# A change to a kernel

A Trainium2 kernel in raw Bass for eight cores. Each change is traced through the code before it is run; then its result is given, and at the end why.

## The inputs

From the reference program:

~~~python
D_MODEL = 1024
BATCH = 1
SEQ = 512
DEPTH = 1
CHUNK = 64
MIX_W = D_MODEL
GLA_HEADS = 4
GLA_DV = MIX_W // 2 // GLA_HEADS
GLA_DK = GLA_DV // 2
GLA_QK_W = GLA_HEADS * GLA_DK
GLA_V_W = GLA_HEADS * GLA_DV
GLA_RANK = 16
GLA_GATE_NORM = 16.0
ATT_HEADS = 8
ATT_DH = (MIX_W - GLA_V_W) // ATT_HEADS
ATT_W = ATT_HEADS * ATT_DH
BAND_CHUNKS = 8
BAND = (BAND_CHUNKS + 1) * CHUNK
REL_CLIP = 128
PEER_HEADS = 8
N_KEYS = 128
N_EXPERTS = N_KEYS * N_KEYS
PEER_DK = 256
PEER_TOPK = 16
PEER_BLOCK = 128
PLE_DIM = 256
RMS_EPS = 1e-6
SPLIT_SIZES = (GLA_QK_W, GLA_QK_W, GLA_V_W, GLA_RANK, GLA_V_W, ATT_W, ATT_W, ATT_W)
SPLIT_POINTS = tuple(int(v) for v in np.cumsum(SPLIT_SIZES)[:-1])
IN_W = sum(SPLIT_SIZES)
kernel_name = 'hybrid_gla_bandattn_peer_ple'
_drawn_inputs = setup_inputs
def setup_inputs(seed: int = 0) -> dict:
    key = jax.random.key(seed)
    ks = jax.random.split(key, 20)
    nrm = jax.random.normal
    D = D_MODEL
    return {
        'x': nrm(ks[0], (BATCH, SEQ, D), jnp.float32),
        'p': nrm(ks[1], (DEPTH, BATCH, SEQ, PLE_DIM), jnp.float32),
        'norm_mix': 1.0 + 0.02 * nrm(ks[2], (DEPTH, D), jnp.float32),
        'w_in': nrm(ks[3], (DEPTH, D, IN_W), jnp.float32) * D ** -0.5,
        'gla_gate_w2': nrm(ks[4], (DEPTH, GLA_RANK, GLA_QK_W), jnp.float32) * GLA_RANK ** -0.5,
        'gla_gate_b': 0.1 * nrm(ks[5], (DEPTH, GLA_QK_W), jnp.float32),
        'gla_head_norm': 1.0 + 0.02 * nrm(ks[6], (DEPTH, GLA_DV), jnp.float32),
        'rel_bias': 0.1 * nrm(ks[7], (DEPTH, ATT_HEADS, 2 * REL_CLIP + 1), jnp.float32),
        'w_out': nrm(ks[8], (DEPTH, MIX_W, D), jnp.float32) * MIX_W ** -0.5,
        'norm_ffn': 1.0 + 0.02 * nrm(ks[9], (DEPTH, D), jnp.float32),
        'peer_wq': nrm(ks[10], (DEPTH, D, PEER_HEADS * PEER_DK), jnp.float32) * D ** -0.5,
        'peer_subkeys': nrm(ks[11], (DEPTH, PEER_HEADS, 2, N_KEYS, PEER_DK // 2), jnp.float32) * (PEER_DK // 2) ** -0.5,
        'peer_u': nrm(ks[12], (DEPTH, N_EXPERTS, D), jnp.float32) * D ** -0.5,
        'peer_v': nrm(ks[13], (DEPTH, N_EXPERTS, D), jnp.float32) * PEER_HEADS ** -0.5,
        'norm_ple': 1.0 + 0.02 * nrm(ks[14], (DEPTH, D), jnp.float32),
        'w_ple_gate': nrm(ks[15], (DEPTH, D, D), jnp.float32) * D ** -0.5,
        'w_ple': nrm(ks[16], (DEPTH, PLE_DIM, D), jnp.float32) * PLE_DIM ** -0.5,
        'final_norm': 1.0 + 0.02 * nrm(ks[17], (D,), jnp.float32),
    }
def setup_inputs(seed=0):
    import zlib
    import numpy as np
    out = dict(_drawn_inputs(seed))
    spreads = {}
    factors = {'gla_head_norm': 3.385,
     'rel_bias': 4.03,
     'norm_ple': 193.778,
     'final_norm': 23.755,
     'norm_ffn': 3.591}
    for name, (base, spread) in spreads.items():
        noise = np.random.default_rng([zlib.crc32(name.encode()), seed]).standard_normal(out[name].shape)
        drawn = base * np.exp(spread * noise) if base else spread * noise
        out[name] = __import__('jax').numpy.asarray(drawn.astype(out[name].dtype))
    for name, factor in factors.items():
        out[name] = (out[name] * factor).astype(out[name].dtype)
    return out
~~~

## The kernel

This version passes the check below. Parts that the changes do not touch are left out, as marked.

~~~python
import numpy as np
import concourse.bass as bass
from concourse import mybir
F32 = mybir.dt.float32
F32R = mybir.dt.float32r
I32 = mybir.dt.int32
U32 = mybir.dt.uint32
ALU = mybir.AluOpType
ACT = mybir.ActivationFunctionType
AX = mybir.AxisListType
P = 128
CORES = 8
SEQ, D = 512, 1024
NT, ND = SEQ // P, D // P
CHUNK = 64
OWN = SEQ - CHUNK
GLA_HEADS, GLA_DK, GLA_DV, RANK = 4, 64, 128, 16
QK_W, V_W = GLA_HEADS * GLA_DK, GLA_HEADS * GLA_DV
NP = GLA_HEADS // 2
ATT_HEADS, ATT_DH = 8, 64
ATT_W = ATT_HEADS * ATT_DH
HP = ATT_HEADS // 2
REL_CLIP = 128
NEAR = REL_CLIP + CHUNK
FAR = SEQ - NEAR
MID = CHUNK // 2
NEG = -1e30
EPS = 1e-6
GATE_NORM = 16.0
PH, NKEYS, TOPK, DK = 8, 128, 16, 128
N_EXPERTS = NKEYS * NKEYS
ROUNDS = PH // 2
PAIRS = ROUNDS * TOPK
PLE = 256
KE = PLE // P
LOWEST = -3.0e38
CAND = [(a, TOPK // (a + 1)) for a in range(TOPK)]
NCAND = sum(n for _, n in CAND)
UC = 256
U_GK, U_GQ, U_AK, U_AQ, U_GV, U_OG, U_AV = 0, 1, (2, 4), (3, 5), 6, 8, 10
U_OUT, U_WQ, U_GATE = 12, 16, 24
N_UNITS = 28
RAW, SPLIT = 4, 3
LAST = N_UNITS - 1
BY_POOL = {3, 7, 9, 11, 13, 15, 17, 18, 19, 20, 21, 23}
LENT, BY_SEQ = 14, range(U_WQ, U_WQ + 2)
BY_PARTS = U_WQ
BY_VALUES, BY_MIXED, BY_KEYS = range(U_WQ + 2, U_WQ + 4), range(U_GATE, U_GATE + 2), range(U_GATE + 2, U_GATE + 3)
G_MIX, G_FFN, G_PLE, G_FINAL = 0, ND, 2 * ND, 3 * ND
FOUND = TOPK // 2
RING, DIAGS, H_ROW = 6, 4, 3
PARTED = 2
PSUM_RING = 6
WARM = 4
class Banks:
    def __init__(self, nc, banks):
        self.banks = banks
        self.full = [nc.alloc_semaphore(f"bank_full{b}") for b in range(len(banks))]
        self.free = [nc.alloc_semaphore(f"bank_free{b}") for b in range(len(banks))]
        self.jobs, self.uses, self.next = {}, [0] * len(banks), 0
    def plan(self, names, ring):
        for name in names:
            b = self.next % ring
            self.jobs[name] = (b, self.uses[b])
            self.uses[b] += 1
            self.next = b + 1
    def all_read(self, b):
        return self.free[b], self.uses[b]
    def at(self, name):
        return self.banks[self.jobs[name][0]]
    def is_free(self, name):
        b, n = self.jobs[name]
        return self.free[b], n
    def is_full(self, name):
        b, n = self.jobs[name]
        return self.full[b], n + 1
    def was_read(self, name):
        b, n = self.jobs[name]
        return self.free[b], n + 1
    def made(self, name):
        return self.full[self.jobs[name][0]], 1
    def read(self, name):
        return self.free[self.jobs[name][0]], 1
class Chain:
    def __init__(self, eng, sem):
        self.eng, self.sem, self.n = eng, sem, 0
    def step(self, ins):
        self.n += 1
        ins.then_inc(self.sem, 1)
    def wait(self, n=None):
        self.eng.wait_ge(self.sem, self.n if n is None else n)
def build(nc, ins, out):
# ... lines 93 to 95 left out
    arena = nc.alloc_sbuf_tensor("arena", [P, (end - base - 64) // 4], F32)
    cursor = [base]
    def room(kib):
        at = cursor[0]
        cursor[0] += int(kib * 1024)
        assert cursor[0] <= end, cursor[0] - end
        return at
    def at(name, shape, offset, dt=F32):
        return nc.alloc_sbuf_tensor_at(name, shape, dt, offset=offset)
    def own(name, shape, dt=F32):
        n = 4
        for s in shape[1:]:
            n *= s
        return at(name, shape, room((n + 31) // 32 * 32 / 1024), dt)
    KB = 1024
    a = room(48)
    XH, XL = at("xg_t_high", [P, ND, SEQ], a, F32R), at("xg_t_low", [P, ND, SEQ], a + 16 * KB, F32R)
    XT, VG, VA = at("x_t", [P, ND, SEQ], a + 32 * KB), \
        at("gla_values", [P, NT, V_W], a + 32 * KB), at("att_values", [P, NT, ATT_W], a + 40 * KB)
    KH = at("att_k_high", [P, HP, SEQ], a + 40 * KB, F32R)
# ... lines 116 to 118 left out
    XR = [at(f"x_rows{t}", [P, D], b + (0, 4, 12, 16)[t] * KB) for t in range(NT)]
    KT, KL, PT = at("att_k_t", [P, HP, SEQ], b), at("att_k_low", [P, HP, SEQ], b, F32R), at("att_p_t", [P, HP, SEQ], b)
    KG, XF = at("gla_k_t", [P, NP, SEQ], b + 8 * KB), at("xf", [P, D], b + 8 * KB)
    OT = at("out_t", [P, ND, CHUNK], b + 8 * KB)
    L, AT = at("log_part", [P, NP, SEQ], b + 12 * KB), at("gla_scores_t", [P, GLA_HEADS, NT * CHUNK], b + 12 * KB)
    hit = at("hit", [P, FOUND, NCAND], b + 12 * KB)
    G = at("log_gates", [P, NP, SEQ], b + 16 * KB)
    HF, HG = at("h_final_t", [P, ND, CHUNK], b + 16 * KB), at("h_final_gained_t", [P, ND, CHUNK], b + 18 * KB)
    c = room(16)
    BIAS, keys_t = at("bias", [P, HP, SEQ], c), at("keys_t", [P, 2 * PH, NKEYS], c)
    S = at("att_scores", [P, HP, SEQ], c + 8 * KB)
    mask = at("valid", [P, SEQ], c + 8 * KB)
    GLR = at("glr_t", [P, SEQ], c + 10 * KB)
# ... lines 132 to 135 left out
    Z = [at(f"ple_gate{j}", [P, 2, CHUNK], c + (8 + j) * KB) for j in range(2)]
    value = at("ple_value_t", [P, ND, CHUNK], c + 12 * KB)
    XI, HS = at("x_own_t", [P, ND, CHUNK], c + 14 * KB), at("h_final_squares_t", [P, ND, CHUNK], c + 14 * KB)
# ... lines 139 to 160 left out
    M2 = own("mixed_split", [P, ND, 2 * CHUNK], F32R)
    HT = at("h_gained_t", [P, ND, CHUNK], cursor[0])
    RD = at("rstd_diag", [P, NT, P], cursor[0])
    MT = own("mixed_t", [P, ND, CHUNK])
    parted_at = cursor[0]
    RB = own("rstd_rows", [P, SEQ])
    QC = own("own_sums", [P, NP, 2, CHUNK])
    QG, Q2 = own("gla_q", [P, NP, CHUNK]), own("gla_q_scaled", [P, NP, 2, CHUNK])
    XO = own("x_own_gained_t", [P, ND, CHUNK])
    XI_IN = at("x_own_t_in", [P, ND, CHUNK], cursor[0])
    QL = at("att_q_low", [P, HP, P], cursor[0], F32R)
    QBD = own("att_q_blocks", [P, HP, P])
    rm_at = cursor[0]
    QH = at("att_q_high", [P, HP, P], rm_at, F32R)
# ... lines 175 to 178 left out
    SG, SQ = own("silu_gate", [P, QK_W]), own("gla_squares", [P, QK_W])
    R2 = [own("halves01", [P, 2 * UC]), at("halves23", [P, 2 * UC], silu_at)]
    R = [R2[j // 2][:, j % 2 * UC:(j % 2 + 1) * UC] for j in range(4)]
# ... lines 182 to 197 left out
    bank = [nc.alloc_psum_tensor(f"bank{j}", [P, SEQ], F32) for j in range(8)]
    acc = bank[PSUM_RING:]
    ps = Banks(nc, bank)
# ... lines 201 to 219 left out
    s_hi, s_gate_hi, s_lo_pool, s_lo_dve = sem("weights_high"), sem("gate_weights_high"), sem("weights_low_pool"), sem("weights_low_dve")
# ... lines 221 to 229 left out
    s_sq, s_mt, s_mh, s_m2 = sem("gla_squared"), sem("gla_out_steps"), sem("mixed_high"), sem("mixed_split_made")
# ... lines 231 to 235 left out
    s_dot, s_gelu, s_diag, s_val = sem("acts_made"), sem("gelu_made"), sem("diag_made"), sem("rows_added")
    s_acc_a, s_acc_d, s_ht = sem("experts_added_act"), sem("experts_added_dve"), sem("h_transposed")
    s_gm, s_hf, s_hs, s_hg = sem("ple_gated"), sem("h_final"), sem("h_final_squared"), \
        sem("h_final_gained")
    s_table, s_final, s_out, s_stored = sem("tables_in"), sem("final_rstd_made"), sem("out_made"), sem("out_stored")
    def low_done(n):
        mine = [k for k in range(n + 1) if (k in BY_POOL) == (n in BY_POOL)]
        return (s_lo_pool if n in BY_POOL else s_lo_dve), len(mine)
    def slot(n):
        for i, n0 in enumerate((LENT, LAST, *BY_SEQ)):
            if n == n0:
                return SPLIT + i
        return (n - 1 if n == LENT + 1 else n) % SPLIT
    places = (*BY_KEYS, *BY_VALUES, *BY_MIXED, LAST, BY_PARTS)
    in_ring = [n for n in range(N_UNITS) if n not in places]
    def raw_slot(n):
        return RAW + places.index(n) if n in places else in_ring.index(n) % RAW
    def raw_parts(n):
        if n == BY_PARTS:
            return [(slice(i * ND // 2, (i + 1) * ND // 2), raw[raw_slot(n)][i][:]) for i in range(2)]
        return [(slice(0, ND), raw[raw_slot(n)][:])]
    def before(n, where):
        return max((k for k in range(n) if where(k) == where(n)), default=None)
    def raw_ready(n):
        return s_raw[raw_slot(n)], 16 * len(raw_parts(n)) * sum(raw_slot(k) == raw_slot(n) for k in range(n + 1))
# ... lines 261 to 266 left out
    def buffer(k):
        o = parts.index("wo0")
        return k - o if o <= k < o + 6 else k % 2
    def was_folded(k):
        o = parts.index("wo0")
        return (s_hmade, (k - o) // 2 + 1) if o <= k < o + 4 else ps.is_full(folds[k])
    tok = [slice(t * P, (t + 1) * P) for t in range(NT)]
    with nc.Block() as block:
# ... lines 275 to 296 left out
            def x_t(d):
                sp.dma_start(XT[:, d, :], ins["x_t"][:, d * SEQ:(d + 1) * SEQ]).then_inc(s_xt[d], 16)
            def first(i):
                sp.dma_start(raw[0][:, 2 * i:2 * i + 2, :].rearrange("p k n -> p (k n)"),
                             ins["weights"][0, :, 2 * i * UC:2 * (i + 1) * UC]).then_inc(s_raw[0] if i == 3 else s_raw0[i], 16)
# ... lines 302 to 347 left out
        def _(pool):
            nc.gpsimd.memset(ident[:], 0.0).then_inc(s_const, 1)
            pool.wait_ge(s_const, 1)
            nc.gpsimd.affine_select(out=ident[:], in_=ident[:], compare_op=ALU.not_equal, fill=1.0, base=0,
                                    pattern=[[-1, P]], channel_multiplier=1).then_inc(s_const, 1)
            pool.wait_ge(s_const, 2)
            nc.gpsimd.affine_select(out=dup[:], in_=ident[:], compare_op=ALU.not_equal, fill=1.0, base=CHUNK,
                                    pattern=[[-1, P]], channel_multiplier=1).then_inc(s_const, 1)
            pool.wait_ge(s_const, 3)
            nc.gpsimd.affine_select(out=dup[:], in_=dup[:], compare_op=ALU.not_equal, fill=1.0, base=-CHUNK,
                                    pattern=[[-1, P]], channel_multiplier=1).then_inc(s_const, 1)
            nc.gpsimd.memset(causal_f[:], 1.0).then_inc(s_const, 1)
            pool.wait_ge(s_const, 5)
            nc.gpsimd.affine_select(out=causal_f[:], in_=causal_f[:], compare_op=ALU.is_ge, fill=0.0, base=CHUNK,
                                    pattern=[[1, CHUNK]], channel_multiplier=-1).then_inc(s_const, 1)
            nc.gpsimd.memset(QBD[:], 0.0).then_inc(s_const, 1)
            nc.gpsimd.iota(iota[:], [[1, NCAND]], base=0, channel_multiplier=0,
                           allow_small_or_imprecise_dtypes=True).then_inc(s_iota, 1)
            def low(n):
                pool.wait_ge(s_hi, n + 1)
                s = slot(n)
                nc.gpsimd.tensor_tensor(wl[s][:], raw[raw_slot(n)][:], wh[s][:].bitcast(F32), ALU.subtract)\
                    .then_inc(s_lo_pool, 1)
            pool.wait_ge(s_gain, 16)
            for d in range(ND):
                pool.wait_ge(s_xt[d], 16)
                nc.gpsimd.tensor_scalar(XO[:, d, :], XT[:, d, OWN:SEQ], gain_t[:, G_FFN + d:G_FFN + d + 1], None, ALU.mult)\
                    .then_inc(s_xo, 1)
            low(3)
            pool.wait_ge(s_bias, 48)
            for h in range(HP):
                nc.gpsimd.tensor_scalar(BIAS[:, h, 0:FAR], mask[:, 0:FAR], bias_far[:, h:h + 1], None, ALU.add)\
                    .then_inc(s_biased, 1)
                nc.gpsimd.tensor_tensor(BIAS[:, h, FAR:SEQ], BIAS[:, h, FAR:SEQ], mask[:, FAR:SEQ], ALU.add)\
                    .then_inc(s_biased, 1)
            for n in sorted(BY_POOL):
                if U_AK[1] < n < U_WQ + 2:
                    low(n)
            pool.wait_ge(s_xi, 16)
            pool.wait_ge(*ps.is_full("wo2"))
            nc.gpsimd.tensor_copy(XI[:], XI_IN[:]).then_inc(s_xi_moved, 1)
            low(U_WQ + 2)
            for j in range(PAIRS):
                if j == 0:
                    pool.wait_ge(*ps.is_full(("wq", 0, 1)))
                if j < 3 or j % FOUND == 0:
                    pool.wait_ge(s_idx, j + 1 if j < 2 else j // FOUND * FOUND + FOUND)
                if j == H_ROW:
                    pool.wait_ge(s_h0_used, 1)
                    for g in range(2):
                        pool.wait_ge(*ps.was_read(f"gain{g}"))
                if RING - len(BY_VALUES) <= j < RING:
                    pool.wait_ge(*low_done(BY_VALUES[j - RING]))
                elif j >= RING:
                    pool.wait_ge(s_val, j - RING + 1)
                if j < PAIRS - PARTED:
                    nc.gpsimd.indirect_dma_start(row[j % RING][:], None, ins["uv"], bass.IndirectOffsetOnAxis(
                        ap=expert[:, j:j + 1], axis=0)).then_inc(s_row[j % RING], 16)
                for n, after in ((U_WQ + 3, RING - 3), (U_WQ + 4, RING - 1), (U_WQ + 5, TOPK - 4), (U_WQ + 7, 2 * TOPK - 4)):
                    if j == after:
                        low(n)
            pool.wait_ge(s_last_idx, 2)
            for part in range(2):
                for k in range(PARTED):
                    j = PAIRS - PARTED + k
                    nc.gpsimd.indirect_dma_start(
                        row[j % RING][:, part * D:(part + 1) * D], None, ins["uv"].rearrange("e (h d) -> (e h) d", h=2),
                        bass.IndirectOffsetOnAxis(ap=last_parts[:, part * PARTED + k:part * PARTED + k + 1], axis=0))\
                        .then_inc(s_row[j % RING] if part else s_last_u[k], 16)
            for d in range(ND):
                if d % 2 == 0:
                    pool.wait_ge(s_hf, d // 2 + 1)
                nc.gpsimd.tensor_scalar(HG[:, d, :], HF[:, d, :], gain_t[:, G_FINAL + d:G_FINAL + d + 1], None, ALU.mult)\
                    .then_inc(s_hg, 1)
        @block.tensor
        def _(pe):
            mm = nc.tensor.matmul
            def columns(name, n, half):
                pe.wait_ge(*low_done(n))
                pe.wait_ge(*ps.is_free(name))
                o, s, col = ps.at(name)[:], slot(n), slice(half * P, (half + 1) * P)
                for d in range(ND):
                    mm(o, wh[s][:, d, col], XH[:, d, :], start=(d == 0), stop=False)
                    mm(o, wh[s][:, d, col], XL[:, d, :], start=False, stop=False)
                    last = mm(o, wl[s][:, d, col], XH[:, d, :], start=False, stop=(d == ND - 1))
                last.then_inc(*ps.made(name))
            def rows(name, n, t):
                pe.wait_ge(*low_done(n))
                pe.wait_ge(*ps.is_free(name))
                o, s = ps.at(name)[:, 0:UC], slot(n)
                for d in range(ND):
                    mm(o, XH[:, d, tok[t]], wh[s][:, d, :], start=(d == 0), stop=False)
                    mm(o, XH[:, d, tok[t]], wl[s][:, d, :], start=False, stop=False)
                    last = mm(o, XL[:, d, tok[t]], wh[s][:, d, :], start=False, stop=(d == ND - 1))
                last.then_inc(*ps.made(name))
            def halves(name, n, split, first=0, end=ND):
                if first == 0:
                    pe.wait_ge(*low_done(n))
                    pe.wait_ge(*ps.is_free(name))
                o, s = ps.at(name)[:, 0:UC], slot(n)
                for d in range(first, end):
                    mm(o, split[:, d, :], wh[s][:, d, :], start=(d == 0), stop=False)
                    last = mm(o, split[:, d, :], wl[s][:, d, :], start=False, stop=(d == ND - 1))
                if end == ND:
                    last.then_inc(*ps.made(name))
            def fold_t(name, k, part0=0, free=True):
                pe.wait_ge(*ps.was_read(parts[k]))
                if free:
                    pe.wait_ge(*ps.is_free(name))
                for i in range(2):
                    last = mm(ps.at(name)[:, (part0 + i) * CHUNK:(part0 + i + 1) * CHUNK], R[buffer(k)][:, i * P:(i + 1) * P],
                              dup[:, 0:CHUNK], start=True, stop=True)
                return last
# ... lines 461 to 560 left out
            for t in range(NT):
                rows(("av", 1, t), U_AV + 1, t)
            pe.wait_ge(*ps.is_free("pv"))
            for h in range(HP):
                if h % 2 == 0:
                    for t in range(NT):
                        pe.wait_ge(*ps.was_read(("av", h // 2, t)))
                pe.wait_ge(*ps.was_read(("p_t", h)))
                for t in range(NT):
                    last = mm(ps.at("pv")[:, h * P:(h + 1) * P], VA[:, t, h * P:(h + 1) * P], PT[:, h, tok[t]],
                              start=(t == 0), stop=(t == NT - 1))
            last.then_inc(*ps.made("pv"))
            def add_t(k):
                fold_t(f"wo{k}_t", 5 + k).then_inc(*ps.made(f"wo{k}_t"))
            pe.wait_ge(s_m2, 1)
            halves("wo0", U_OUT, M2, 0, GLA_HEADS)
            halves("wo1", U_OUT + 1, M2, 0, GLA_HEADS)
            halves("wo2", U_OUT + 2, M2, 0, GLA_HEADS // 2)
            pe.wait_ge(s_m2, 2)
            halves("wo0", U_OUT, M2, GLA_HEADS)
            halves("wo1", U_OUT + 1, M2, GLA_HEADS)
            add_t(0)
            halves("wo2", U_OUT + 2, M2, GLA_HEADS // 2)
            add_t(1)
            halves("wo3", U_OUT + 3, M2, 0, ND // 2)
            add_t(2)
# ... lines 587 to 598 left out
            def query_t(r):
                for half in range(2):
                    name = ("q_t", r, half)
                    fold_t(name, 9 + 2 * r + half).then_inc(*ps.made(name))
            def key_scores(r):
                pe.wait_ge(*ps.is_free(("sc", r)))
                for half in range(2):
                    pe.wait_ge(*ps.was_read(("q_t", r, half)))
                    for side in range(2):
                        last = mm(ps.at(("sc", r))[half * CHUNK:(half + 1) * CHUNK, side * NKEYS:(side + 1) * NKEYS],
                                  QT[:, 2 * half + side, :], keys_t[:, 2 * (half * ROUNDS + r) + side, :],
                                  start=True, stop=True)
                last.then_inc(*ps.made(("sc", r)))
            def embed():
                pe.wait_ge(*ps.is_free("value"))
                for d in range(ND):
                    for k in range(KE):
                        last = mm(ps.at("value")[:, d * CHUNK:(d + 1) * CHUNK], w_emb[k][:, d * P:(d + 1) * P], p_t[:, k, :],
                                  start=(k == 0), stop=(k == KE - 1))
                last.then_inc(*ps.made("value"))
            def query(r, half):
                halves(("wq", r, half), U_WQ + 2 * r + half, X2)
# ... lines 621 to 671 left out
            def squares(k):
                if k == 0:
                    pe.wait_ge(*ps.is_free("final"))
                pe.wait_ge(s_hs, k + 1)
                for d in (2 * k, 2 * k + 1):
                    last = mm(ps.at("final")[:, 0:CHUNK], ones[:, 0:P], HS[:, d, :], start=(d == 0), stop=(d == ND - 1))
                if k == 3:
                    last.then_inc(*ps.made("final"))
            def fold_gate(k):
                fold_t(f"g{k}_t", 17 + k).then_inc(*ps.made(f"g{k}_t"))
# ... lines 682 to 698 left out
        def _(act):
            A = nc.scalar.activation
            def high(n, part=None):
                act.wait_ge(*raw_ready(n))
                if n in BY_SEQ:
                    act.wait_ge(*ps.is_full(("av", 1, NT - 1)))
                elif n == LENT:
                    act.wait_ge(*ps.is_full("gla_o"))
                elif n >= SPLIT:
                    act.wait_ge(*ps.is_full(unit_last[before(n, slot)]))
                for d, came in raw_parts(n):
                    if part is not None:
                        d = slice(part * ND // 2, (part + 1) * ND // 2)
                        came = came[:, d, :]
                    made = A(wh[slot(n)][:, d, :], came, ACT.Copy)
                if part != 0:
                    made.then_inc(s_hi, 1)
            def high_gate(n, half):
                if half == 0:
                    act.wait_ge(*raw_ready(n))
                    if n == LAST:
                        for k in range(2):
                            act.wait_ge(*low_done(U_WQ + 5 + k))
                    else:
                        act.wait_ge(*ps.is_full(unit_last[before(n, slot)]))
                for d in range(half * ND // 2, (half + 1) * ND // 2):
                    last = A(wh[slot(n)][:, d, :], raw[raw_slot(n)][:, d, :], ACT.Copy,
                             scale=gain_t[:, G_PLE + d:G_PLE + d + 1])
                last.then_inc(s_gate_hi, 1)
            def halves(name, **factor):
                k = parts.index(name)
                act.wait_ge(*ps.is_full(name))
                if before(k, buffer) is not None:
                    act.wait_ge(*was_folded(before(k, buffer)))
                A(R[buffer(k)][:], ps.at(name)[:, 0:UC], ACT.Copy, **factor).then_inc(*ps.read(name))
            def x_high(d):
                act.wait_ge(s_xt[d], 16)
                A(XH[:, d, :], XT[:, d, :], ACT.Copy, scale=gain_t[:, G_MIX + d:G_MIX + d + 1]).then_inc(s_xh, 1)
# ... lines 737 to 781 left out
            def value_rows(v, half, t):
                name, to = (v, half, t), VG if v == "gv" else VA
                act.wait_ge(*ps.is_full(name))
                A(to[:, t, half * UC:(half + 1) * UC], ps.at(name)[:, 0:UC], ACT.Copy, scale=rstd[:, t:t + 1]).then_inc(*ps.read(name))
# ... lines 786 to 807 left out
            A(SQ[:], ps.at("gla_o")[:, 0:UC], ACT.Square).then_inc(s_sq, 1)
            act.wait_ge(*ps.was_read("og_t"))
            A(SG[:], SG[:], ACT.Silu).then_inc(s_sg, 1)
            value_rows("av", 0, 0)
            act.wait_ge(*ps.is_full("gla_ssq"))
            A(RM[:], ps.at("gla_ssq")[:, 0:UC], ACT.Sqrt, scale=1.0 / GLA_DV, bias=eps[:]).then_inc(*ps.read("gla_ssq"))
            value_rows("av", 0, 2)
            high(13)
            high(LENT)
            act.wait_ge(s_mt, 2)
            A(M2[:, 0:GLA_HEADS, 0:CHUNK], MT[:, 0:GLA_HEADS, :], ACT.Copy).then_inc(s_mh, 1)
            for t in range(0, NT, 2):
                value_rows("av", 1, t)
            high(15)
            high(BY_SEQ[0])
            act.wait_ge(*ps.was_read("pv"))
            A(M2[:, GLA_HEADS:ND, 0:CHUNK], MT[:, GLA_HEADS:ND, :], ACT.Copy).then_inc(s_mh, 1)
            high(BY_SEQ[1])
            def own_norm(k, h, junk):
                A(junk, h[:], ACT.Square, accum_out=ssq[:, k:k + 1]).then_inc(s_ssq, 1)
                act.wait_ge(s_ssq, k + 1)
                A(rms[:, k:k + 1], ssq[:, k:k + 1], ACT.Sqrt, scale=1.0 / D, bias=eps[:]).then_inc(s_rms, 1)
            def own_high(k):
                if k == 0:
                    act.wait_ge(*low_done(BY_PARTS))
                act.wait_ge(*ps.was_read(f"wo{k}_t"))
                A(X2[:, 2 * k:2 * k + 2, 0:CHUNK], HT[:, 2 * k:2 * k + 2, :], ACT.Copy).then_inc(s_x2h, 1)
            def query_t(r, half):
                act.wait_ge(*ps.is_full(("q_t", r, half)))
                if r:
                    act.wait_ge(*ps.is_full(("sc", r - 1)))
                A(QT[:, 2 * half:2 * half + 2, :], ps.at(("q_t", r, half))[:, 0:P].rearrange("p (s t) -> p s t", s=2),
                  ACT.Copy).then_inc(*ps.read(("q_t", r, half)))
            halves("wo0")
            halves("wo1")
# ... lines 843 to 860 left out
            def gate_exp(r):
                act.wait_ge(s_best, r + 1)
                A(gate[:, r * TOPK:(r + 1) * TOPK], best[:, r, :], ACT.Exp, scale=rstd[:, NT:NT + 1], bias=nbest[:, r:r + 1],
                  accum_out=gsum[:, r:r + 1]).then_inc(s_gexp, 1)
# ... lines 865 to 898 left out
            def sigmoid(k):
                act.wait_ge(*ps.is_full(f"g{k}_t"))
                if k >= 2:
                    act.wait_ge(s_hf, k - 1)
                A(Z[k % 2][:].rearrange("p d t -> p (d t)"), ps.at(f"g{k}_t")[:, 0:P], ACT.Sigmoid)\
                    .then_inc(*ps.read(f"g{k}_t"))
            act.wait_ge(s_rstd, NT + 2)
            for k in range(4):
# ... lines 907 to 913 left out
            act.wait_ge(*ps.is_full("final"))
            A(final[:], ps.at("final")[:, 0:CHUNK], ACT.Sqrt, scale=1.0 / D, bias=eps[:]).then_inc(*ps.read("final"))
        @block.vector
        def _(dve):
            V_ = nc.vector
            def low(n):
                dve.wait_ge(s_hi, n + 1)
                if n == LENT:
                    dve.wait_ge(*ps.is_full(("p_t", HP - 1)))
                for d, came in raw_parts(n):
                    last = V_.tensor_tensor(wl[slot(n)][:, d, :], came, wh[slot(n)][:, d, :].bitcast(F32), ALU.subtract)
                last.then_inc(s_lo_dve, 1)
            def low_gate(n, half):
                dve.wait_ge(s_gate_hi, 2 * (n - U_GATE) + half + 1)
                for d in range(half * ND // 2, (half + 1) * ND // 2):
                    last = V_.scalar_tensor_tensor(out=wl[slot(n)][:, d, :], in0=raw[raw_slot(n)][:, d, :],
                                                   scalar=gain_t[:, G_PLE + d:G_PLE + d + 1],
                                                   in1=wh[slot(n)][:, d, :].bitcast(F32), op0=ALU.mult, op1=ALU.subtract)
                if half:
                    last.then_inc(s_lo_dve, 1)
            def invert(k):
                dve.wait_ge(s_rms, k + 1)
                V_.reciprocal(rstd[:, k:k + 1], rms[:, k:k + 1]).then_inc(s_rstd, 1)
                dve.wait_ge(s_rstd, k + 1)
            V_.memset(ones[:], 1.0).then_inc(s_dconst, 1)
            V_.memset(eps[:], EPS).then_inc(s_dconst, 1)
            def x_low(d):
                dve.wait_ge(s_xh, d + 1)
                V_.scalar_tensor_tensor(out=XL[:, d, :], in0=XT[:, d, :], scalar=gain_t[:, G_MIX + d:G_MIX + d + 1],
                                        in1=XH[:, d, :].bitcast(F32), op0=ALU.mult, op1=ALU.subtract).then_inc(s_xl, 1)
            for i in range(4):
                d = slice(2 * i, 2 * i + 2)
                dve.wait_ge(*((s_hi, 1) if i == 3 else (s_hi0, i + 1)))
                V_.tensor_tensor(wl[0][:, d, :], raw[0][:, d, :], wh[0][:, d, :].bitcast(F32), ALU.subtract)\
                    .then_inc(s_lo_dve if i == 3 else s_lo0, 1)
# ... lines 949 to 965 left out
            def scaled(dst, name, rows=P):
                dve.wait_ge(*ps.is_full(name))
                V_.tensor_tensor(dst, ps.at(name)[0:rows, :], RB[0:rows, :], ALU.mult).then_inc(*ps.read(name))
# ... lines 969 to 1033 left out
            def value_rows(v, half, t):
                name, to = (v, half, t), VG if v == "gv" else VA
                dve.wait_ge(*ps.is_full(name))
                V_.tensor_scalar(to[:, t, half * UC:(half + 1) * UC], ps.at(name)[:, 0:UC], rstd[:, t:t + 1], None, ALU.mult)\
                    .then_inc(*ps.read(name))
# ... lines 1039 to 1045 left out
            for par in range(2):
# ... lines 1047 to 1051 left out
                V_.copy_predicated(AT[:, par::2, past:past + CHUNK], causal[:].unsqueeze(1).broadcast_to([P, NP, CHUNK]),
                                   s[:, :, past:past + CHUNK]).then_inc(*ps.read(name))
            dve.wait_ge(s_biased, 2 * HP)
            for h in range(HP):
                name = ("score", h)
                dve.wait_ge(*ps.is_full(name))
                V_.scalar_tensor_tensor(out=S[:, h, :], in0=ps.at(name)[:], scalar=ATT_DH ** -0.5, in1=BIAS[:, h, :],
                                        op0=ALU.mult, op1=ALU.add).then_inc(*ps.read(name))
                dve.wait_ge(*ps.was_read(name))
                V_.tensor_reduce(nmax[:, h:h + 1], S[:, h, :], AX.X, ALU.max, negate=True).then_inc(s_mx, 1)
            for h in range(HP):
                dve.wait_ge(s_p, h + 1)
                V_.reciprocal(rinv[:, h:h + 1], rsum[:, h:h + 1]).then_inc(s_ri, 1)
                dve.wait_ge(s_ri, h + 1)
                V_.tensor_scalar(S[:, h, :], S[:, h, :], rinv[:, h:h + 1], None, ALU.mult).then_inc(s_pn, 1)
            for t in range(1, NT, 2):
                value_rows("gv", 1, t)
            low(10)
            low(12)
            dve.wait_ge(*ps.is_full("og_t"))
            V_.tensor_tensor(SG[:].rearrange("p (h t) -> p h t", h=GLA_HEADS),
                             ps.at("og_t")[:, 0:UC].rearrange("p (h t) -> p h t", h=GLA_HEADS),
                             RB[:, OWN:SEQ].unsqueeze(1).broadcast_to([P, GLA_HEADS, CHUNK]), ALU.mult)\
                .then_inc(*ps.read("og_t"))
            value_rows("av", 0, 1)
            dve.wait_ge(*ps.was_read("gla_ssq"))
            V_.reciprocal(RM[:], RM[:]).then_inc(s_mt, 1)
            dve.wait_ge(s_mt, 1)
            mixed = MT[:, 0:GLA_HEADS, :].rearrange("p h t -> p (h t)")
            V_.tensor_tensor(mixed, ps.at("gla_o")[:, 0:UC], RM[:], ALU.mult).then_inc(*ps.read("gla_o"))
            dve.wait_ge(*ps.was_read("gla_o"))
            dve.wait_ge(s_sg, 1)
            V_.scalar_tensor_tensor(out=mixed, in0=mixed, scalar=head_norm[:], in1=SG[:], op0=ALU.mult,
                                    op1=ALU.mult).then_inc(s_mt, 1)
            def mixed_low(k, a, b):
                dve.wait_ge(s_mh, k + 1)
                V_.tensor_tensor(M2[:, a:b, CHUNK:2 * CHUNK], MT[:, a:b, :], M2[:, a:b, 0:CHUNK].bitcast(F32),
                                 ALU.subtract).then_inc(s_m2, 1)
            value_rows("av", 0, 3)
            low(LENT)
            for h in range(HP):
                name = ("p_t", h)
                dve.wait_ge(*ps.is_full(name))
                V_.tensor_copy(PT[:, h, :], ps.at(name)[:]).then_inc(*ps.read(name))
            mixed_low(0, 0, GLA_HEADS)
            for t in range(1, NT, 2):
                value_rows("av", 1, t)
            dve.wait_ge(*ps.is_full("pv"))
            o = ps.at("pv")[:].rearrange("p (h t) -> p h t", h=HP)
            V_.tensor_copy(MT[0:ATT_DH, GLA_HEADS:ND, :], o[0:ATT_DH, :, 0:CHUNK])
            V_.tensor_copy(MT[ATT_DH:P, GLA_HEADS:ND, :], o[ATT_DH:P, :, CHUNK:P]).then_inc(*ps.read("pv"))
            mixed_low(1, GLA_HEADS, ND)
            low(U_WQ)
            def add_t(k):
                name = f"wo{k}_t"
                dve.wait_ge(*ps.is_full(name))
                for d in (2 * k, 2 * k + 1):
                    o = ps.at(name)[:, (d % 2) * CHUNK:(d % 2 + 1) * CHUNK]
                    last = V_.scalar_tensor_tensor(out=HT[:, d, :], in0=o, scalar=gain_t[:, G_FFN + d:G_FFN + d + 1],
                                                   in1=XO[:, d, :], op0=ALU.mult, op1=ALU.add)
                last.then_inc(*ps.read(name))
            def own_low(k):
                dve.wait_ge(s_x2h, k + 1)
                V_.tensor_tensor(X2[:, 2 * k:2 * k + 2, CHUNK:2 * CHUNK], HT[:, 2 * k:2 * k + 2, :],
                                 X2[:, 2 * k:2 * k + 2, 0:CHUNK].bitcast(F32), ALU.subtract).then_inc(s_x2l, 1)
            dve.wait_ge(s_xo, ND)
            for k in range(4):
                add_t(k)
                own_low(k)
            runs, off = [], 0
            for x, n in CAND:
                if runs and runs[-1][2] == n:
                    runs[-1][1] += 1
                else:
                    runs.append([x, 1, n, off])
                off += n
            ch = Chain(dve, s_sel)
            def pairs(dst, first, scale, second):
                for x, nx, n, o in runs:
                    ch.step(V_.scalar_tensor_tensor(
                        out=dst[:, o:o + nx * n].rearrange("p (a b) -> p a b", b=n),
                        in0=first[:, x:x + nx].unsqueeze(2).broadcast_to([P, nx, n]), scalar=scale,
                        in1=second[:, 0:n].unsqueeze(1).broadcast_to([P, nx, n]), op0=ALU.mult, op1=ALU.add))
            def best_keys(r):
# ... lines 1136 to 1140 left out
                V_.max_index(idx[:, 0, 0:8], top[:, 0, 0:8], sc[0])
                V_.max_index(idx[:, 1, 0:8], top[:, 1, 0:8], sc[1]).then_inc(*ps.read(("sc", r)))
                ch.step(V_.match_replace(rest[:, 0, :], top[:, 0, 0:8], sc[0], LOWEST))
                dve.wait_ge(*ps.was_read(("sc", r)))
                if r == 0:
                    ch.step(V_.scalar_tensor_tensor(out=exf[:, 0:1], in0=idx[:, 0, 0:1], scalar=float(NKEYS),
# ... lines 1147 to 1154 left out
            def candidates(r):
                ch.wait()
                pairs(cv, top[:, 0, :], 1.0, top[:, 1, :])
                values = ch.n
                ch.step(V_.max_index(idx[:, 0, 8:16], top[:, 0, 8:16], rest[:, 0, :]))
                ch.wait(values)
                ch.step(V_.max(best[:, r, 0:8], cv[:]))
                chosen = ch.n
                ch.step(V_.max_index(idx[:, 1, 8:16], top[:, 1, 8:16], rest[:, 1, :]))
                ch.wait(chosen)
                ch.step(V_.max_index(pos[:, 0:8], best[:, r, 0:8], cv[:]))
                placed = ch.n
                ch.wait(placed - 1)
                pairs(ce, idx[:, 0, :], float(NKEYS), idx[:, 1, :])
                ch.wait(placed)
            def second_best(r):
                ch.step(V_.match_replace(cr[:], best[:, r, 0:8], cv[:], LOWEST))
                ch.wait()
                ch.step(V_.max(best[:, r, 8:16], cr[:]))
                ch.wait()
                V_.tensor_scalar(nbest[:, r:r + 1], best[:, r, 0:1], rstd[:, NT:NT + 1], -1.0, ALU.mult, ALU.mult)\
                    .then_inc(s_best, 1)
                ch.step(V_.max_index(pos[:, 8:16], best[:, r, 8:16], cr[:]))
                ch.wait()
            def found(r, first, end):
                mine = slice(first, end)
                ch.step(V_.tensor_copy(posf[:, mine], pos[:, mine]))
                ch.wait()
                if r == 0:
                    dve.wait_ge(s_iota, 1)
                for j in range(first, end):
                    ch.step(V_.scalar_tensor_tensor(out=hit[:, j % FOUND, :], in0=iota[:], scalar=posf[:, j:j + 1], in1=ce[:],
                                                    op0=ALU.is_equal, op1=ALU.mult, accum_out=exf[:, j:j + 1]))
                ch.wait()
                V_.tensor_copy(expert[:, r * TOPK + first:r * TOPK + end], exf[:, mine]).then_inc(s_idx, end - first)
            def gates(r):
                dve.wait_ge(s_gexp, r + 1)
                V_.reciprocal(ginv[:, r:r + 1], gsum[:, r:r + 1]).then_inc(s_gate, 1)
                dve.wait_ge(s_gate, 2 * r + 1)
                g = gate[:, r * TOPK:(r + 1) * TOPK]
                V_.tensor_scalar(g, g, ginv[:, r:r + 1], None, ALU.mult).then_inc(s_gate, 1)
                dve.wait_ge(s_gate, 2 * r + 2)
            def weigh(j):
                if j == 0:
                    for g in range(2):
                        dve.wait_ge(*ps.was_read(f"gain{g}"))
                u = row[j % RING][:, 0:D]
                dve.wait_ge(*((s_row[j % RING], 16 * (j // RING + 1)) if j < PAIRS - PARTED
                              else (s_last_u[j - PAIRS + PARTED], 16)))
                V_.scalar_tensor_tensor(out=u, in0=u, scalar=1.0, in1=XF[:], op0=ALU.mult, op1=ALU.mult,
# ... lines 1205 to 1208 left out
                V_.tensor_scalar(diag[j % DIAGS][:], dup[:], gel[:, j:j + 1], gate[:, j:j + 1], ALU.mult, ALU.mult)\
                    .then_inc(s_diag, 1)
            best_keys(0)
            candidates(0)
            found(0, 1, 2)
            found(0, 2, FOUND)
            invert(NT)
            for g in range(2):
                mine = slice(g * SEQ, (g + 1) * SEQ)
                dve.wait_ge(*ps.is_full(f"gain{g}"))
                V_.scalar_tensor_tensor(out=XF[:, mine], in0=H0[:, mine], scalar=rstd[:, NT:NT + 1],
                                        in1=ps.at(f"gain{g}")[:], op0=ALU.mult, op1=ALU.mult).then_inc(*ps.read(f"gain{g}"))
            second_best(0)
            found(0, FOUND, TOPK)
            gates(0)
            for r in range(ROUNDS):
                for i in range(TOPK):
# ... lines 1226 to 1238 left out
                                for part in range(2):
                                    V_.tensor_scalar(last_parts[:, part * PARTED:(part + 1) * PARTED],
                                                     exf[:, TOPK - PARTED:TOPK], 2.0, float(part), ALU.mult, ALU.add)\
                                        .then_inc(s_last_idx, 1)
                        elif i == 12:
                            gates(r + 1)
                    if r == 0 and i == 14:
                        low(U_WQ + 6)
                    for n, where in ((U_GATE, (2, 2)), (U_GATE + 1, (3, 2)), (U_GATE + 2, (3, 5)), (LAST, (3, 8))):
                        for half in range(2):
                            if where == (r, i - half):
                                low_gate(n, half)
            dve.wait_ge(s_val, PAIRS + 1)
            V_.tensor_copy(H[:, SEQ:D], acc[1][:]).then_inc(s_acc_d, 1)
            for g in range(2):
                dve.wait_ge(s_x2h, 4 + g + 1)
                V_.tensor_tensor(X2[:, 4 * g:4 * g + 4, CHUNK:2 * CHUNK], acc[g][:, 0:UC].rearrange("p (d t) -> p d t", d=4),
                                 X2[:, 4 * g:4 * g + 4, 0:CHUNK].bitcast(F32), ALU.subtract).then_inc(s_x2l, 1)
            invert(NT + 1)
            dve.wait_ge(*ps.was_read("value"))
            for k in range(4):
                mine = slice(2 * k, 2 * k + 2)
                dve.wait_ge(*ps.was_read(f"g{k}_t"))
                V_.tensor_tensor(Z[k % 2][:], Z[k % 2][:], value[:, mine, :], ALU.mult).then_inc(s_gm, 1)
                dve.wait_ge(s_gm, k + 1)
                V_.tensor_tensor(HF[:, mine, :], Z[k % 2][:], acc[k // 2][:, k % 2 * P:(k % 2 + 1) * P]
                                 .rearrange("p (d t) -> p d t", d=2), ALU.add).then_inc(s_hf, 1)
                dve.wait_ge(s_hf, k + 1)
                V_.tensor_tensor(HS[:, mine, :], HF[:, mine, :], HF[:, mine, :], ALU.mult).then_inc(s_hs, 1)
            dve.wait_ge(*ps.was_read("final"))
            V_.reciprocal(final[:], final[:]).then_inc(s_final, 1)
            dve.wait_ge(s_final, 1)
# ... lines 1271 to 1275 left out
_SHAPES = {
# ... lines 1277 to 1281 left out
def kernel(x, p, norm_mix, w_in, gla_gate_w2, gla_gate_b, gla_head_norm, rel_bias, w_out, norm_ffn, peer_wq, peer_subkeys,
# ... lines 1283 to 1286 left out
    ins = {n: nc.dram_tensor(n, s, F32, kind="ExternalInput").ap() for n, s in _SHAPES.items()}
    out = nc.dram_tensor("out_t", (P, ND * CHUNK), F32, kind="ExternalOutput").ap()
    build(nc, ins, out)
    def rows(w):
        w = np.asarray(w)
        return w.reshape(-1, P, w.shape[1]).transpose(1, 0, 2)
# ... lines 1293 to 1300 left out
    where = np.minimum(2 * REL_CLIP, 2 * REL_CLIP + np.arange(CHUNK)[:, None] - np.arange(NEAR)[None, :])
    def by_pair(b):
        return np.ascontiguousarray(b.reshape(HP, 2, CHUNK, -1).transpose(1, 2, 0, 3).reshape(P, HP, -1))
# ... lines 1304 to 1326 left out
        mine = np.concatenate([np.zeros((pad, D), seq.dtype), seq[:seen]])
# ... lines 1328 to 1338 left out
~~~

## The check

Each version is built for the chip and then run in the instruction-level simulator with its race detector on. The run must end, and the outputs must be finite and agree with the reference within bounds. A version can fail by a data race, a semaphore race, a deadlock, NaN or inf, wrong values, a read of memory that it has not written, or a refusal by the build. The simulator fills memory that was never written with NaN and refuses most reads of bytes that still belong to an earlier tile. The race detector takes semaphore waits and drains, with what follows from them, as order. Queue order serves between TensorE's matmuls and transposes, except in the row-tile case below; on another engine it does not order a compute instruction's write after an earlier compute instruction's read, whatever the distance. It also counts as data races, when nothing orders them, two engines on one PSUM bank and 32-partition quadrant, reads included; two matmuls from different row tiles of one tiling mode into one bank and quadrant; and two Pool instructions in which different Q7 cores both read or both write the same 16 partitions, the cores being counted from each operand's start partition. A wait on an engine's compute instruction covers its earlier compute instructions. Most reads of SBUF or PSUM bytes last written under another tensor's name are refused, padding included.

## Change 1, to the kernel above

~~~diff
--- before.py
+++ after.py
@@ -42,7 +42,8 @@
 N_UNITS = 28
 RAW, SPLIT = 4, 3
 LAST = N_UNITS - 1
-BY_POOL = {3, 7, 9, 11, 13, 15, 17, 18, 19, 20, 21, 23}
+BY_POOL = (3, 7, 9)
+MADE = (*range(15), 16, 15, *range(17, N_UNITS))
 LENT, BY_SEQ = 14, range(U_WQ, U_WQ + 2)
 BY_PARTS = U_WQ
 BY_VALUES, BY_MIXED, BY_KEYS = range(U_WQ + 2, U_WQ + 4), range(U_GATE, U_GATE + 2), range(U_GATE + 2, U_GATE + 3)
@@ -239,8 +240,10 @@
         sem("h_final_gained")
     s_table, s_final, s_out, s_stored = sem("tables_in"), sem("final_rstd_made"), sem("out_made"), sem("out_stored")
     def low_done(n):
-        mine = [k for k in range(n + 1) if (k in BY_POOL) == (n in BY_POOL)]
+        mine = [k for k in MADE[:MADE.index(n) + 1] if (k in BY_POOL) == (n in BY_POOL)]
         return (s_lo_pool if n in BY_POOL else s_lo_dve), len(mine)
+    def high_done(n):
+        return s_hi, MADE.index(n) + 1
     def slot(n):
         for i, n0 in enumerate((LENT, LAST, *BY_SEQ)):
             if n == n0:
@@ -364,7 +367,7 @@
             nc.gpsimd.iota(iota[:], [[1, NCAND]], base=0, channel_multiplier=0,
                            allow_small_or_imprecise_dtypes=True).then_inc(s_iota, 1)
             def low(n):
-                pool.wait_ge(s_hi, n + 1)
+                pool.wait_ge(*high_done(n))
                 s = slot(n)
                 nc.gpsimd.tensor_tensor(wl[s][:], raw[raw_slot(n)][:], wh[s][:].bitcast(F32), ALU.subtract)\
                     .then_inc(s_lo_pool, 1)
@@ -380,13 +383,11 @@
                     .then_inc(s_biased, 1)
                 nc.gpsimd.tensor_tensor(BIAS[:, h, FAR:SEQ], BIAS[:, h, FAR:SEQ], mask[:, FAR:SEQ], ALU.add)\
                     .then_inc(s_biased, 1)
-            for n in sorted(BY_POOL):
-                if U_AK[1] < n < U_WQ + 2:
-                    low(n)
+            low(7)
+            low(9)
             pool.wait_ge(s_xi, 16)
             pool.wait_ge(*ps.is_full("wo2"))
             nc.gpsimd.tensor_copy(XI[:], XI_IN[:]).then_inc(s_xi_moved, 1)
-            low(U_WQ + 2)
             for j in range(PAIRS):
                 if j == 0:
                     pool.wait_ge(*ps.is_full(("wq", 0, 1)))
@@ -403,9 +404,6 @@
                 if j < PAIRS - PARTED:
                     nc.gpsimd.indirect_dma_start(row[j % RING][:], None, ins["uv"], bass.IndirectOffsetOnAxis(
                         ap=expert[:, j:j + 1], axis=0)).then_inc(s_row[j % RING], 16)
-                for n, after in ((U_WQ + 3, RING - 3), (U_WQ + 4, RING - 1), (U_WQ + 5, TOPK - 4), (U_WQ + 7, 2 * TOPK - 4)):
-                    if j == after:
-                        low(n)
             pool.wait_ge(s_last_idx, 2)
             for part in range(2):
                 for k in range(PARTED):
@@ -577,6 +575,7 @@
             halves("wo1", U_OUT + 1, M2, 0, GLA_HEADS)
             halves("wo2", U_OUT + 2, M2, 0, GLA_HEADS // 2)
             pe.wait_ge(s_m2, 2)
+            pe.wait_ge(*ps.was_read("pv"))
             halves("wo0", U_OUT, M2, GLA_HEADS)
             halves("wo1", U_OUT + 1, M2, GLA_HEADS)
             add_t(0)
@@ -818,10 +817,14 @@
             A(M2[:, 0:GLA_HEADS, 0:CHUNK], MT[:, 0:GLA_HEADS, :], ACT.Copy).then_inc(s_mh, 1)
             for t in range(0, NT, 2):
                 value_rows("av", 1, t)
+            high(BY_SEQ[0])
             high(15)
-            high(BY_SEQ[0])
-            act.wait_ge(*ps.was_read("pv"))
-            A(M2[:, GLA_HEADS:ND, 0:CHUNK], MT[:, GLA_HEADS:ND, :], ACT.Copy).then_inc(s_mh, 1)
+            act.wait_ge(*ps.is_full("pv"))
+            for par in range(2):
+                mine = slice(par * ATT_DH, (par + 1) * ATT_DH)
+                A(M2[mine, GLA_HEADS:ND, 0:CHUNK],
+                  ps.at("pv")[mine, :].rearrange("p (h t) -> p h t", h=HP)[:, :, par * CHUNK:(par + 1) * CHUNK], ACT.Copy)\
+                    .then_inc(s_mh, 1)
             high(BY_SEQ[1])
             def own_norm(k, h, junk):
                 A(junk, h[:], ACT.Square, accum_out=ssq[:, k:k + 1]).then_inc(s_ssq, 1)
@@ -917,7 +920,7 @@
         def _(dve):
             V_ = nc.vector
             def low(n):
-                dve.wait_ge(s_hi, n + 1)
+                dve.wait_ge(*high_done(n))
                 if n == LENT:
                     dve.wait_ge(*ps.is_full(("p_t", HP - 1)))
                 for d, came in raw_parts(n):
@@ -1067,6 +1070,7 @@
             for t in range(1, NT, 2):
                 value_rows("gv", 1, t)
             low(10)
+            low(11)
             low(12)
             dve.wait_ge(*ps.is_full("og_t"))
             V_.tensor_tensor(SG[:].rearrange("p (h t) -> p h t", h=GLA_HEADS),
@@ -1083,25 +1087,28 @@
             dve.wait_ge(s_sg, 1)
             V_.scalar_tensor_tensor(out=mixed, in0=mixed, scalar=head_norm[:], in1=SG[:], op0=ALU.mult,
                                     op1=ALU.mult).then_inc(s_mt, 1)
-            def mixed_low(k, a, b):
-                dve.wait_ge(s_mh, k + 1)
-                V_.tensor_tensor(M2[:, a:b, CHUNK:2 * CHUNK], MT[:, a:b, :], M2[:, a:b, 0:CHUNK].bitcast(F32),
-                                 ALU.subtract).then_inc(s_m2, 1)
             value_rows("av", 0, 3)
+            low(13)
             low(LENT)
             for h in range(HP):
                 name = ("p_t", h)
                 dve.wait_ge(*ps.is_full(name))
                 V_.tensor_copy(PT[:, h, :], ps.at(name)[:]).then_inc(*ps.read(name))
-            mixed_low(0, 0, GLA_HEADS)
+            dve.wait_ge(s_mh, 1)
+            V_.tensor_tensor(M2[:, 0:GLA_HEADS, CHUNK:2 * CHUNK], MT[:, 0:GLA_HEADS, :], M2[:, 0:GLA_HEADS, 0:CHUNK].bitcast(F32),
+                             ALU.subtract).then_inc(s_m2, 1)
             for t in range(1, NT, 2):
                 value_rows("av", 1, t)
-            dve.wait_ge(*ps.is_full("pv"))
-            o = ps.at("pv")[:].rearrange("p (h t) -> p h t", h=HP)
-            V_.tensor_copy(MT[0:ATT_DH, GLA_HEADS:ND, :], o[0:ATT_DH, :, 0:CHUNK])
-            V_.tensor_copy(MT[ATT_DH:P, GLA_HEADS:ND, :], o[ATT_DH:P, :, CHUNK:P]).then_inc(*ps.read("pv"))
-            mixed_low(1, GLA_HEADS, ND)
-            low(U_WQ)
+            low(BY_SEQ[0])
+            for par in range(2):
+                mine = slice(par * ATT_DH, (par + 1) * ATT_DH)
+                dve.wait_ge(s_mh, 2 + par)
+                last = V_.tensor_tensor(M2[mine, GLA_HEADS:ND, CHUNK:2 * CHUNK],
+                                        ps.at("pv")[mine, :].rearrange("p (h t) -> p h t", h=HP)
+                                        [:, :, par * CHUNK:(par + 1) * CHUNK],
+                                        M2[mine, GLA_HEADS:ND, 0:CHUNK].bitcast(F32), ALU.subtract)
+                last.then_inc(*(ps.read("pv") if par else (s_m2, 1)))
+            low(15)
             def add_t(k):
                 name = f"wo{k}_t"
                 dve.wait_ge(*ps.is_full(name))
@@ -1118,6 +1125,9 @@
             for k in range(4):
                 add_t(k)
                 own_low(k)
+                if k == 1:
+                    low(BY_SEQ[1])
+            low(U_WQ + 2)
             runs, off = [], 0
             for x, n in CAND:
                 if runs and runs[-1][2] == n:
@@ -1212,6 +1222,7 @@
             candidates(0)
             found(0, 1, 2)
             found(0, 2, FOUND)
+            low(U_WQ + 3)
             invert(NT)
             for g in range(2):
                 mine = slice(g * SEQ, (g + 1) * SEQ)
@@ -1242,8 +1253,9 @@
                                         .then_inc(s_last_idx, 1)
                         elif i == 12:
                             gates(r + 1)
-                    if r == 0 and i == 14:
-                        low(U_WQ + 6)
+                    for n, where in ((U_WQ + 4, (0, 4)), (U_WQ + 5, (0, 7)), (U_WQ + 6, (0, 14)), (U_WQ + 7, (1, 14))):
+                        if where == (r, i):
+                            low(n)
                     for n, where in ((U_GATE, (2, 2)), (U_GATE + 1, (3, 2)), (U_GATE + 2, (3, 5)), (LAST, (3, 8))):
                         for half in range(2):
                             if where == (r, i - half):
~~~

### Trace

1. Hunks in the diff's order.
 - `BY_POOL` shrinks to (3, 7, 9), and `MADE` puts unit 16 before 15.
 - `low_done` counts along `MADE`, and `high_done` is new. These touch `s_lo_pool`, `s_lo_dve` and `s_hi`.
 - Pool `low` waits `high_done`. Its lows of 11, 13, 15, 17, 18, 19, 20, 21 and 23 are gone.
 - PE adds `was_read("pv")` before the second half of wo0.
 - ACT swaps high(15) and high(16), and copies bank pv straight into `M2` in two partition halves.
 - DVE gains low(11), low(13), low(16) before pv, low(15), low(17), 18, 19, 20, 21 and 23. It subtracts from bank pv directly, and `MT[:, 4:8]` is no longer written.

2. Counts of `s_hi`. `MADE` is 0..14, 16, 15, 17..27. `high_done(14)` = 15, `high_done(16)` = 16, `high_done(15)` = 17, `high_done(17)` = 18. ACT issues `high(13)`, `high(LENT)`, `high(BY_SEQ[0])`, `high(15)`, `high(BY_SEQ[1])`, which is the same order. Units 18 to 23 have index n, so their value stays n + 1 and left-out calls see no shift.

3. Counts of `s_lo_*`. Pool issues low(3), low(7), low(9), giving 1, 2, 3. The printed DVE sequence is 10, 11, 12, 13, 14, 16, 15, 17, 18, 19, then 20 at (0,4), 21 at (0,7), 22 at (0,14), 23 at (1,14), then gates 24 to 27. That is `MADE` without 3, 7 and 9. `low_done(10)` = 8, `low_done(11)` = 9, `low_done(14)` = 12, `low_done(16)` = 13, `low_done(15)` = 14, `low_done(27)` = 25. `low_gate` increments once, on half 1. Each semaphore keeps one incrementing engine, so no other increment can meet a wait.

4. Do the moved writes overtake PE readers of `wl`?
 - low(11) writes wl[2], last used by unit 8. high(11) waits `is_full(unit_last[8])`, and DVE waits s_hi 12.
 - low(13) writes wl[1]. high(13) waits for unit 10's last, ("av",0,3).
 - low(15): slot(15) = 14 % 3 = 2, previous user 11, so high(15) waits for ("av",1,3).
 - low(18) has slot 0 after 12, 19 has slot 1 after 13, 20 has slot 2 after 15, 21 has slot 0 after 18. Each is closed by high's wait on the slot's previous unit.

5. low(16) now runs before pv is read. Is wl[5] still in use? `high` waits for ("av",1,NT-1) for both `BY_SEQ` units. That fits storage in XH and XL: two wh and two wl at 8 KiB each are 32 KiB, the size of that pair. The address lines are left out. If they lie there, the last reader is that av job, ordered through s_hi 16. Had wl[5] covered `VA` or `PT`, pv would still read it, but no printed line says so.

6. Does low(16) make a cycle with pv? high(16) needs raw 16 and ("av",1,3) full. PE makes the av rows before pv and needs only low_done(11) and free banks. DVE reads ("av",0,1), ("av",0,3) and the p_t banks before it reaches low(16), and ("av",1,1) and ("av",1,3) come just before. pv needs those reads and `p_t`, none behind low(16). The load of raw 16 is left out. `parted_at` is taken at `RB`, whose printed use at og_t is earlier. A load gated on the read of pv would deadlock, but that is not visible.

7. Raw ring. Unit 15 is index 15, slot 3, previous 11. Unit 17 is index 16, slot 0, previous 12. Unit 20 is slot 1 after 13, 21 is slot 2 after 14, 22 is slot 3 after 15, 23 is slot 0 after 17. high(15) needs low(11), which DVE issues before low(12). low(17) needs raw 17, hence low(12). No printed dependency points forward; SP's waits are left out.

8. Bank pv. ACT waits `is_full("pv")` and copies partitions 0 to 63 (s_mh = 2), then 64 to 127 (s_mh = 3). DVE waits `2 + par`. Can both engines be on the bank at once? Yes: DVE par 0 on quadrants 0 and 1 beside ACT par 1 on quadrants 2 and 3. The Trainium skill's PSUM page allows different quadrants of one bank at the same time. DVE par 1 waits s_mh 3, so ACT has finished there. DVE's missing direct wait on pv full is carried by s_mh 2.

9. Operands. `ps.at("pv")[mine, :]` becomes [64, 4, 128], then columns par*64 to par*64+64, giving [64, 4, 64]. The destination `M2[mine, 4:8, 0:64]` has that shape. The old code took `o[0:64, :, 0:64]` and `o[64:128, :, 64:128]`, the same values. The DVE subtraction has one PSUM input and one SBUF input at the same start partition, which is legal. The output stays float32r in SBUF.

10. `M2` and PE. s_m2 becomes 1, then 2 at par 0; par 1 increments only `ps.read("pv")`. PE waits s_m2 2 and `was_read("pv")`, so both halves are present, and ACT's copies through DVE's waits. Does the first part of wo0, d = 0..3, touch these bytes? No, the new writes are d = 4..7. The pv bank's free count rises once, as planned.

11. `MT` and `HT` share bytes. The last `MT` reads are ACT's first copy (s_mh 1, waited on by DVE) and DVE's subtraction (s_m2 1). add_t(0) waits for wo0_t full, behind PE's s_m2 2. That orders both reads before `HT` is written. No printed reader of `MT[:, 4:8]` remains.

12. Removed ACT wait on `was_read("pv")` before high(17). wh[6] needs at most av and pv finished, and ACT still waits pv full. The `R` buffers are written after wo0 is full, which now follows pv's read through PE's new wait. XI is copied after wo2 full, and wo2's matmuls followed low_done(14), so wl[3] under it is finished.

13. Pool without its lows. At j = 0 it waits for ("wq",0,1) full, covering units 16 and 17. At j = 4 it waits low_done(18) = 16, at j = 5 low_done(19) = 17, now DVE's, so the raw bytes under rows 4 and 5 have been read. For `LAST`, ACT waits low_done(21) and low_done(22), both DVE's.

14. Could DVE's new lows wait on ACT work that needs later DVE work? low(17) comes after own_low(1), and high(17) precedes `halves("wo0")` on ACT, so it closes. low(18) needs high(18), whose slot wait is wo0 full, available already. low(19) sits before `invert(NT)` and `second_best(0)`. It would hang if ACT issued high(19) after gate_exp(0). low(20) at (0,4) and low(21) at (0,7) depend likewise on left-out ACT lines. high(21)'s slot wait is ("wq",1,0), which needs low(18), already issued. low(22) at (0,14) is unchanged and implies high(20) and high(21) by then, but not by steps 4 and 7. This is open, with no printed cycle.

15. Weighing. The riskiest new access is shared reading of bank pv by ACT and DVE; the separate quadrants and `dve.wait_ge(s_mh, 2 + par)` close it. Counts, values and WAR orders hold in the printed lines. What remains is the left-out position of high(19..21) and the load of unit 16, where a deadlock would arise. The forecast is a pass, with deadlock as the leading alternative.

Verdict before the run: it passes the check (chance of passing: 75 in 100).

### Result

The version passed the check. It also gave the right result on a Trainium2 chip.

## Why change 1 passed

A near version deadlocked:

~~~text
DeadlockException: Deadlock detected!
simulate(): machine quiescent with 43 timeline(s) still parked — deadlock:
  core 0 I-1640: parked on SemWait { wait: SyncWait { sync_type: semaphore, id: 115, ant_name: Some("bank_free7"), wait_mode: sem_ge_imm, wait_value: Some(6), wait_reg: None }, receive_overhead_ns: 29 }
  core 0 I-2414: parked on SemWait { wait: SyncWait { sync_type: semaphore, id: 144, ant_name: Some("h_made"), wait_mode: sem_ge_imm, wait_value: Some(1), wait_reg: None }, receive_overhead_ns: 8 }
[cut]
~~~

From that version to this one:

~~~diff
--- before.py
+++ after.py
@@ -575,5 +575,6 @@
             halves("wo1", U_OUT + 1, M2, 0, GLA_HEADS)
             halves("wo2", U_OUT + 2, M2, 0, GLA_HEADS // 2)
-            pe.wait_ge(s_m2, 3)
+            pe.wait_ge(s_m2, 2)
+            pe.wait_ge(*ps.was_read("pv"))
             halves("wo0", U_OUT, M2, GLA_HEADS)
             halves("wo1", U_OUT + 1, M2, GLA_HEADS)
@@ -1107,5 +1108,5 @@
                                         [:, :, par * CHUNK:(par + 1) * CHUNK],
                                         M2[mine, GLA_HEADS:ND, 0:CHUNK].bitcast(F32), ALU.subtract)
-                last.then_inc(s_m2, 1)
+                last.then_inc(*(ps.read("pv") if par else (s_m2, 1)))
             low(15)
             def add_t(k):
~~~

The fragile place is bank pv. ACT now copies it straight into `M2`, and DVE reads it after `dve.wait_ge(s_mh, 2 + par)`. That wait puts ACT's read of the same partition half first; the skill's PSUM page allows different quadrants of one bank at once. The old DVE copy that ended in `ps.read("pv")` is removed, so another instruction must release the bank. Here `last.then_inc(*(ps.read("pv") if par else (s_m2, 1)))` does so after the second half.

`Banks.plan` counts pv as a use. Each later `is_free` on that bank, or `all_read`, therefore expects one increment of its free semaphore from pv. The near version used `last.then_inc(s_m2, 1)` for both halves and waited `pe.wait_ge(s_m2, 3)`. The `M2` handover was complete, but no printed line released the bank. Its run parked on `bank_free7` at value 6. Bank 7 is likely pv's, and the `h_made` wait at 1 likely follows from it; neither mapping is printed.

The passing version gives the second half's single increment to the bank and lets PE wait `s_m2` 2 plus `was_read("pv")`, which covers both `M2` halves. The deciding rule, one release per planned use, comes from the code; the message shows its breach. The chip run also gave the right result.

The trace in hindsight. The forecast was right. Step 10 decided it: "par 1 increments only `ps.read("pv")`" and "The pv bank's free count rises once, as planned"; step 8 closed the bank sharing. Recounted: `high_done(16)` = 16, `low_done(16)` = 13, `low_done(27)` = 25, `s_mh` 2 then 3, raw slots 3, 0, 1, 2, 3, 0. Steps 5, 6, 7, 12 and 14 rested partly on left-out lines: where wl[5] and wl[3] lie, the load of unit 16, SP's waits, and where ACT issues high(19) to high(21). The result shows that none of these races or deadlocks in the simulator, and the chip run was right. The only deadlock shown is the near version's, from a missing release that the trace did check.

To carry over. When a change replaces the instruction that released a planned PSUM bank, count the increments of that bank's free semaphore against its planned uses, as well as the waits on the data. If every reader of a use signals only a data semaphore, the bank's next user is left waiting.
